# A change to a kernel

A Trainium2 kernel in Tile. Each change is traced through the code before it is run; then its result is given, and at the end why.

## The inputs

From the reference program:

~~~python
D_MODEL = 1024
BATCH = 1
SEQ = 1024
DEPTH = 2
N_MIXERS = 2
HG_HEADS = 8
HG_DK = D_MODEL // HG_HEADS
HG_DV = D_MODEL // HG_HEADS
HG_KDIM = HG_HEADS * HG_DK
HG_VDIM = HG_HEADS * HG_DV
HG_CHUNK = 64
N_HGRN = (DEPTH + 1) // 2
LRU_WIDTH = D_MODEL
LRU_BLOCKS = 4
LRU_BW = LRU_WIDTH // LRU_BLOCKS
CONV_WIDTH = 4
LRU_C = 8.0
N_LRU = DEPTH // 2
D_FF = ((8 * D_MODEL // 3 + 255) // 256) * 256
EPS = 1e-6
kernel_name = "hgrn2_rglru_interleaved_trunk"
_drawn_inputs = setup_inputs
def setup_inputs(seed: int = 0) -> dict:
    key = jax.random.key(seed)
    ks = jax.random.split(key, 24)
    f32 = jnp.float32
    D = D_MODEL
    def nrm(k, shape, fan_in):
        return jax.random.normal(k, shape, f32) * (fan_in ** -0.5)
    x = jax.random.normal(ks[0], (BATCH, SEQ, D), f32)
    norm_mix = 1.0 + 0.02 * jax.random.normal(ks[1], (DEPTH, D), f32)
    norm_ffn = 1.0 + 0.02 * jax.random.normal(ks[2], (DEPTH, D), f32)
    norm_final = 1.0 + 0.02 * jax.random.normal(ks[3], (D,), f32)
    hgrn_w_in = nrm(ks[4], (N_HGRN, D, 2 * HG_KDIM + 2 * HG_VDIM), D)
    hgrn_lb = 0.1 * jax.random.normal(ks[5], (N_HGRN + 1, HG_KDIM), f32)
    hgrn_norm = 1.0 + 0.02 * jax.random.normal(ks[6], (N_HGRN, HG_DV), f32)
    hgrn_w_out = nrm(ks[7], (N_HGRN, HG_VDIM, D), HG_VDIM)
    lru_w_in = nrm(ks[8], (N_LRU, D, 2 * LRU_WIDTH), D)
    lru_conv_w = nrm(ks[9], (N_LRU, CONV_WIDTH, LRU_WIDTH), CONV_WIDTH)
    lru_conv_b = 0.01 * jax.random.normal(ks[10], (N_LRU, LRU_WIDTH), f32)
    lru_wa = nrm(ks[11], (N_LRU, LRU_BLOCKS, LRU_BW, LRU_BW), LRU_BW)
    lru_ba = 0.01 * jax.random.normal(ks[12], (N_LRU, LRU_WIDTH), f32)
    lru_wx = nrm(ks[13], (N_LRU, LRU_BLOCKS, LRU_BW, LRU_BW), LRU_BW)
    lru_bx = 0.01 * jax.random.normal(ks[14], (N_LRU, LRU_WIDTH), f32)
    a0 = jax.random.uniform(ks[15], (N_LRU, LRU_WIDTH), f32, 0.9, 0.999)
    s = a0 ** (1.0 / LRU_C)
    lru_lambda = jnp.log(s) - jnp.log1p(-s)
    lru_w_out = nrm(ks[16], (N_LRU, LRU_WIDTH, D), LRU_WIDTH)
    ffn_w_in = nrm(ks[17], (DEPTH, D, 2 * D_FF), D)
    ffn_w_out = nrm(ks[18], (DEPTH, D_FF, D), D_FF)
    return {"x": x, "norm_mix": norm_mix, "norm_ffn": norm_ffn, "norm_final": norm_final,
            "hgrn_w_in": hgrn_w_in, "hgrn_lb": hgrn_lb, "hgrn_norm": hgrn_norm, "hgrn_w_out": hgrn_w_out,
            "lru_w_in": lru_w_in, "lru_conv_w": lru_conv_w, "lru_conv_b": lru_conv_b,
            "lru_wa": lru_wa, "lru_ba": lru_ba, "lru_wx": lru_wx, "lru_bx": lru_bx,
            "lru_lambda": lru_lambda, "lru_w_out": lru_w_out,
            "ffn_w_in": ffn_w_in, "ffn_w_out": ffn_w_out}
def setup_inputs(seed=0):
    import zlib
    import numpy as np
    out = dict(_drawn_inputs(seed))
    spreads = {}
    factors = {'norm_ffn': 2.933,
     'norm_final': 27.164,
     'hgrn_lb': 6.736,
     'hgrn_norm': 4.136,
     'lru_ba': 200.0,
     'lru_bx': 64.0,
     'lru_conv_b': 8.0,
     'lru_wa': 3.044}
    for name, (base, spread) in spreads.items():
        noise = np.random.default_rng([zlib.crc32(name.encode()), seed]).standard_normal(out[name].shape)
        drawn = base * np.exp(spread * noise) if base else spread * noise
        out[name] = __import__('jax').numpy.asarray(drawn.astype(out[name].dtype))
    for name, factor in factors.items():
        out[name] = (out[name] * factor).astype(out[name].dtype)
    return out
~~~

## The kernel

This version passes the check below.

~~~python
from contextlib import ExitStack
import concourse.bass as bass
import concourse.tile as tile
from concourse import mybir
from concourse.masks import make_identity
from concourse._compat import with_exitstack
F32 = mybir.dt.float32
F32R = mybir.dt.float32r
I32 = mybir.dt.int32
U8 = mybir.dt.uint8
AF = mybir.ActivationFunctionType
ALU = mybir.AluOpType
P = 128
H = 512
EPS = 1e-6
GELU_C = 0.7978845608028654
N_ST, N_BC, N_OUT = 7000.0, 3000.0, 1500.0
G_LV, G_PK, G_PU, G_PO, LAG = 1300.0, 1000.0, 1500.0, 5500.0, 1000.0
@with_exitstack
def tile_trunk(
    ctx: ExitStack,
    tc: tile.TileContext,
    x: bass.AP,
    norm_mix: bass.AP,
    norm_ffn: bass.AP,
    norm_final: bass.AP,
    hgrn_w_in: bass.AP,
    hgrn_lb: bass.AP,
    hgrn_norm: bass.AP,
    hgrn_w_out: bass.AP,
    lru_w_in: bass.AP,
    lru_conv_w: bass.AP,
    lru_conv_b: bass.AP,
    lru_wa: bass.AP,
    lru_ba: bass.AP,
    lru_wx: bass.AP,
    lru_bx: bass.AP,
    lru_lambda: bass.AP,
    lru_w_out: bass.AP,
    ffn_w_in: bass.AP,
    ffn_w_out: bass.AP,
    out: bass.AP,
    stop: int = 99,
):
    nc = tc.nc
    _, S, D = x.shape
    KT = D // P
    NHALF = S // H
    CPH = H // P
    DFF = ffn_w_out.shape[1]
    NH = hgrn_w_in.shape[2] // (4 * P)
    NB = lru_wa.shape[1]
    cp = ctx.enter_context(tc.tile_pool(name="const", bufs=1))
    sp = ctx.enter_context(tc.tile_pool(name="work", bufs=2))
    ps = ctx.enter_context(tc.tile_pool(name="psum", bufs=8, space=bass.MemoryType.PSUM))
    dp = ctx.enter_context(tc.tile_pool(name="spill", bufs=1, space=bass.MemoryType.DRAM))
    keep = tc.keep_in_program_order
    fix = [True]
    def ordered(f):
        def g(*args, **kwargs):
            ins = f(*args, **kwargs)
            return keep(ins) if fix[0] else ins
        return g
    tt = ordered(nc.vector.tensor_tensor)
    ts = ordered(nc.vector.tensor_scalar)
    stt = ordered(nc.vector.scalar_tensor_tensor)
    vcopy = ordered(nc.vector.tensor_copy)
    act = ordered(nc.scalar.activation)
    dma = ordered(nc.sync.dma_start)
    mm = nc.tensor.matmul
    BUFS = {"slab": 57, "raw": 3, "whi": 6, "wlo": 6, "F": 1}
    def t2k(tag, name, dtype=F32):
        return sp.tile([P, H], dtype, tag=tag, name=name, bufs=BUFS.get(tag, 2))
    def slab(name, dtype=F32):
        return t2k("slab", name, dtype)
    def psb(name):
        return ps.tile([P, H], F32, tag="p", name=name, bufs=8)
    def pe(ins):
        return keep(ins)
    ident = cp.tile([P, P], F32, name="ident")
    make_identity(nc, ident[:])
    ones = cp.tile([P, P], F32, name="ones")
    nc.vector.memset(ones[:], 1.0)
    identi = cp.tile([P, P], U8, name="identi")
    nc.vector.tensor_copy(identi[:], ident[:])
    masks = {}
    for m in (1, 2, 4, 8, 16, 32):
        mf = t2k("D", f"mf{m}")[:, :P]
        nc.gpsimd.memset(mf, 0.0)
        v = mf.rearrange("p (b h m) -> p b h m", h=2, m=m)[:, :, 1, :]
        nc.gpsimd.memset(v, 1.0)
        nb = P // (2 * m)
        nc.gpsimd.affine_select(
            out=v, in_=v, pattern=[[-2 * m, nb], [0, m]], compare_op=ALU.is_ge, fill=0.0, base=0, channel_multiplier=1
        )
        nc.gpsimd.affine_select(
            out=v, in_=v, pattern=[[2 * m, nb], [0, m]], compare_op=ALU.is_ge, fill=0.0, base=m - 1, channel_multiplier=-1
        )
        mi = cp.tile([P, P], U8, name=f"mask{m}")
        nc.gpsimd.tensor_copy(mi[:], mf)
        masks[m] = mi
    xT = [cp.tile([P, S], F32, name=f"xT{d}") for d in range(KT)]
    def half_of(d, half):
        return xT[d][:, half * H : (half + 1) * H]
    ss0 = [cp.tile([P, CPH, 2], F32, name=f"ss0_{half}") for half in range(NHALF)]
    xr = {}
    def load_x(half):
        for j in range(D // H):
            for i in range(CPH):
                t0 = half * H + i * P
                xr[half, i, j] = slab(f"xr{half}_{i}_{j}")
                dma(xr[half, i, j][:], x[0, t0 : t0 + P, j * H : (j + 1) * H])
    def turn_x(half, ds, copy):
        for d in ds:
            pt = psb(f"ptx{half}_{d}")
            dj = (d * P) % H
            for i in range(CPH):
                pe(nc.tensor.transpose(pt[:, i * P : (i + 1) * P], xr[half, i, d * P // H][:, dj : dj + P], ident[:]))
            copy(half_of(d, half), pt[:])
    def square_x(half, i, j):
        junk = t2k("A", f"junk{half}_{i}_{j}")
        act(junk[:], xr[half, i, j][:], AF.Square, accum_out=ss0[half][:, i, j : j + 1])
    def factors_x(half):
        st = sp.tile([P, CPH], F32, tag="st0", name=f"st0_{half}")
        tt(st[:], ss0[half][:, :, 0], ss0[half][:, :, 1], ALU.add)
        return rsqrt(f"n0{half}", st[:], 1.0 / D, CPH)
    def split(name, src, tag="slab", lo_engine=None):
        hi = t2k({"slab": "slab", "w": "whi"}[tag], f"hi_{name}", F32R)
        lo = t2k({"slab": "slab", "w": "wlo"}[tag], f"lo_{name}", F32R)
        act(hi[:], src, AF.Copy)
        (lo_engine.tensor_tensor if lo_engine else tt)(lo[:], src, hi[:], ALU.subtract)
        return hi, lo
    def load(name, src, shape):
        raw = sp.tile(shape, F32, tag="raw", name=f"raw_{name}", bufs=BUFS["raw"])
        dma(raw[:], src)
        return raw
    def w_cols(name, w, c0, tag="w"):
        raw = load(name, w[:, c0 : c0 + P].rearrange("(k p) f -> p k f", p=P), [P, KT, P])
        res = []
        for j in range(KT // 4):
            hi, lo = split(f"{name}_{j}", raw[:, 4 * j : 4 * j + 4, :].rearrange("p k f -> p (k f)"), tag)
            res += [(hi[:, k * P : (k + 1) * P], lo[:, k * P : (k + 1) * P]) for k in range(4)]
        return res
    def w_row(name, w, r):
        raw = load(name, w[r : r + P, :], [P, D])
        res = []
        for j in range(D // H):
            hi, lo = split(f"{name}_{j}", raw[:, j * H : (j + 1) * H], "w")
            res += [(hi[:, k * P : (k + 1) * P], lo[:, k * P : (k + 1) * P]) for k in range(4)]
        return res
    clock = [0.0]
    jobs, cores = [], []
    def step(c):
        try:
            c[1] = clock[0] + next(c[0])
        except StopIteration:
            (cores if c in cores else jobs).remove(c)
    def tick(ns):
        clock[0] += ns
        for c in jobs[:]:
            if c[1] <= clock[0]:
                step(c)
        for c in cores[:2]:
            if c[1] <= clock[0] and (c is cores[0] or cores[0][2]["tail"]):
                step(c)
    def start(gen):
        c = [gen, clock[0]]
        jobs.append(c)
        return c
    def finish(c):
        while c in jobs:
            step(c)
    def gemm(pt, ops, first=True, last=True, skip=False, ns=648):
        n = len(ops)
        for i, ((wh, wl), (xh, xl)) in enumerate(ops):
            st = (first and i == 0, last and i == n - 1)
            pe(mm(pt, wh, xh, start=st[0], stop=False, skip_group_check=skip))
            pe(mm(pt, wh, xl, start=False, stop=False, skip_group_check=skip))
            pe(mm(pt, wl, xh, start=False, stop=st[1], skip_group_check=skip))
            tick(ns)
    def rsqrt(name, src, scale, n):
        m = sp.tile([P, n], F32, tag="rs_m", name=f"rm_{name}")
        ts(m[:], src, scale, EPS, ALU.mult, ALU.add)
        yi = sp.tile([P, n], I32, tag="rs_i", name=f"ri_{name}")
        ts(yi[:], m[:].bitcast(I32), -0.5, 1597463007.0, ALU.mult, ALU.add)
        y = yi[:].bitcast(F32)
        for it in range(3):
            a = sp.tile([P, n], F32, tag="rs_a", name=f"ra_{name}_{it}")
            yn = sp.tile([P, n], F32, tag="rs_y", name=f"ry_{name}_{it}")
            tt(a[:], y, y, ALU.mult)
            stt(a[:], a[:], -0.5, m[:], ALU.mult, ALU.mult)
            stt(yn[:], a[:], 1.5, y, ALU.add, ALU.mult)
            y = yn[:]
        return y
    def norm_stats(name, half):
        acc = t2k("u", f"acc_{name}")
        act(acc[:], half_of(0, half), AF.Square)
        for d in range(1, KT):
            sq = t2k("A", f"sq_{name}_{d}")
            act(sq[:], half_of(d, half), AF.Square)
            tt(acc[:], acc[:], sq[:], ALU.add)
        yield N_ST
        st = psb(f"st_{name}")
        for i in range(CPH):
            pe(mm(st[:, i : i + 1], acc[:, i * P : (i + 1) * P], ones[:, 0:1], start=True, stop=True))
        return rsqrt(name, st[:, :CPH], 1.0 / D, CPH)
    def row_scale(name, rs):
        dg = sp.tile([P, CPH, P], F32, tag="slab", name=f"dg_{name}", bufs=BUFS["slab"])
        tt(
            dg[:],
            ident[:].unsqueeze(1).to_broadcast([P, CPH, P]),
            rs.unsqueeze(2).to_broadcast([P, CPH, P]),
            ALU.mult,
        )
        yield N_BC
        bc = psb(f"bc_{name}")
        for i in range(CPH):
            pe(mm(bc[:, i * P : (i + 1) * P], ones[:], dg[:, i, :], start=True, stop=True))
        return bc
    hn = {}
    def norm_half(name, wname, wi, half, rs=None):
        nm = f"{name}{half}"
        if rs is None:
            rs = yield from norm_stats(nm, half)
        bc = yield from row_scale(nm, rs)
        hn[half] = []
        for d in range(KT):
            h = slab(f"hf_{nm}_{d}")
            stt(h[:], half_of(d, half), pc(wname, wi * KT + d), bc[:], ALU.mult, ALU.mult)
            hi, lo = split(f"hn_{nm}_{d}", h[:], lo_engine=nc.gpsimd if d % 2 else None)
            hn[half].append((hi[:], lo[:]))
            yield 0.0
    sops = {}
    def norm_strassen(name, wname, wi, half):
        nm = f"{name}{half}"
        rs = yield from norm_stats(nm, half)
        bc = yield from row_scale(nm, rs)
        K2 = KT // 2
        def normed(d):
            h = slab(f"hs_{nm}_{d}")
            stt(h[:], half_of(d, half), pc(wname, wi * KT + d), bc[:], ALU.mult, ALU.mult)
            return h
        if half == 0:
            sops["f"] = []
            for d in range(KT):
                h = normed(d)
                sops["f"].append(h)
                key = "11" if d < K2 else "21"
                sops.setdefault(key, []).append(split(f"b_{nm}_{d}", h[:], lo_engine=nc.gpsimd if d % 2 else None))
            return
        b11, b21 = sops["f"][:K2], sops["f"][K2:]
        b12, b22, t3 = [], [], []
        sops["t2"] = []
        for j in range(K2):
            b12.append(normed(j))
            b22.append(normed(K2 + j))
            t = slab(f"t3_{nm}_{j}")
            tt(t[:], b22[j][:], b12[j][:], ALU.subtract)
            t3.append(t)
            t = slab(f"t2_{nm}_{j}")
            tt(t[:], t3[j][:], b11[j][:], ALU.add)
            sops["t2"].append(split(f"t2_{nm}_{j}", t[:], lo_engine=nc.gpsimd))
            tt(b11[j][:], b12[j][:], b11[j][:], ALU.subtract)
            tt(b21[j][:], t[:], b21[j][:], ALU.subtract)
        for k, v in (("t1", b11), ("t3", t3), ("t4", b21), ("22", b22)):
            sops[k] = [
                split(f"{k}_{nm}_{j}", v[j][:], lo_engine=nc.gpsimd if j % 3 == 1 else None) for j in range(K2)
            ]
    def hn_ops(ws, half):
        return list(zip(ws, hn[half]))
    def add_x(d, half, po):
        xs = half_of(d, half)
        tt(xs, xs, po[:], ALU.add)
    def lower_bounds():
        lbm, lb0, lb1, omlb = small("lbm"), small("lb0"), small("lb1"), small("omlb")
        tt(lbm[:], pcs("lb", 0, KT), pcs("lb", KT, KT), ALU.max)
        tt(lb0[:], pcs("lb", 0, KT), lbm[:], ALU.subtract)
        tt(lb1[:], pcs("lb", KT, KT), lbm[:], ALU.subtract)
        act(lb0[:], lb0[:], AF.Exp)
        act(lb1[:], lb1[:], AF.Exp)
        tt(lb0[:], lb0[:], lb1[:], ALU.add)
        nc.vector.reciprocal(lb0[:], lb0[:])
        tt(omlb[:], lb1[:], lb0[:], ALU.mult)
        return omlb
    def hgrn(norms, after):
        w_in, w_out = hgrn_w_in[0], hgrn_w_out[0]
        KD = NH * P
        omlb = lower_bounds()
        ats = [sp.tile([P, CPH, P], F32, tag="slab", name=f"at{i}", bufs=BUFS["slab"]) for i in range(2)]
        for a in ats:
            nc.gpsimd.memset(a[:], 0.0)
        n_at = [0]
        state = {}
        def core(h, half, hd, qt, ft, kt, gt, vt, sink, flags):
            nm = f"{h}_{half}"
            ct = lambda a, c: a[:, c * P : (c + 1) * P]
            at = ats[n_at[0] % 2]
            n_at[0] += 1
            lv = psb(f"lv0_{nm}")
            for c in range(CPH):
                pe(mm(ct(lv, c), ct(kt, c), ct(qt, c), start=True, stop=True))
            nc.vector.copy_predicated(
                at[:], identi[:].unsqueeze(1).to_broadcast([P, CPH, P]), lv[:].rearrange("p (c t) -> p c t", t=P)
            )
            qp = t2k("D", f"qp_{nm}")
            tt(qp[:], qt[:], ft[:], ALU.mult)
            yield G_LV
            Tt = t2k("F", f"T_{nm}")
            T, off, m = ft[:], 0, 1
            while m < P:
                lv = psb(f"lv{m}_{nm}")
                if m < 64:
                    for c in range(CPH):
                        pe(mm(ct(lv, c), ct(kt, c), ct(qp, c), start=True, stop=True))
                    sel = lambda a: a.rearrange("p c (b h m) -> p c b h m", h=2, m=m)[:, :, :, 1, :]
                    msk = masks[m][:].rearrange("p (b h m) -> p b h m", h=2, m=m)[:, :, 1, :]
                    msk = msk.unsqueeze(1).to_broadcast([P, CPH, P // (2 * m), m])
                else:
                    for c in range(CPH):
                        pe(
                            mm(
                                lv[0:64, c * 64 : (c + 1) * 64],
                                kt[:, c * P : c * P + 64],
                                qp[:, c * P + 64 : (c + 1) * P],
                                start=True,
                                stop=True,
                            )
                        )
                n2 = H // (2 * m)
                Tv = T.rearrange("p (n h) -> p n h", h=2)
                qv = qp[:].rearrange("p (n h m) -> p n h m", h=2, m=m)[:, :, 1, :]
                kv = kt[:].rearrange("p (n h m) -> p n h m", h=2, m=m)[:, :, 0, :]
                tt(kv, kv, Tv[:, :, 1:2].to_broadcast([P, n2, m]), ALU.mult)
                tt(qv, qv, Tv[:, :, 0:1].to_broadcast([P, n2, m]), ALU.mult)
                Tn = Tt[:, off : off + n2]
                off += n2
                tt(Tn, Tv[:, :, 0], Tv[:, :, 1], ALU.mult)
                if m < 64:
                    nc.vector.copy_predicated(sel(at[:]), msk, sel(lv[:].rearrange("p (c t) -> p c t", t=P)))
                else:
                    nc.scalar.copy(at[0:64, :, 64:P], lv[0:64, : CPH * 64].rearrange("p (c t) -> p c t", t=64))
                T, m = Tn, 2 * m
                yield G_LV
            pk = psb(f"pk_{nm}")
            for c in range(CPH):
                pe(nc.tensor.transpose(ct(pk, c), ct(kt, c), ident[:]))
            kT = slab(f"kT_{nm}")
            act(kT[:], pk[:], AF.Copy)
            yield G_PK
            pu = psb(f"pu_{nm}")
            vs = lambda c: vt[c // 2][:, (c % 2) * 2 * P + hd * P : (c % 2) * 2 * P + (hd + 1) * P]
            Ss = [state.get(h)]
            St = slab(f"S_{nm}")
            for c in range(CPH):
                pe(mm(ct(pu, c), ct(kT, c), vs(c), start=True, stop=True))
            for c in range(CPH):
                if half == NHALF - 1 and c == CPH - 1:
                    continue
                S1 = ct(St, c)
                if Ss[-1] is None:
                    nc.vector.tensor_copy(S1, ct(pu, c))
                else:
                    stt(S1, Ss[-1], T[:, c : c + 1], ct(pu, c), ALU.mult, ALU.add)
                Ss.append(S1)
            state[h] = Ss[-1]
            yield G_PU
            po = psb(f"po_{nm}")
            for c in range(CPH):
                pe(mm(ct(po, c), at[:, c, :], vs(c), start=True, stop=Ss[c] is None))
                if Ss[c] is not None:
                    pe(mm(ct(po, c), ct(qp, c), Ss[c], start=False, stop=True))
            sq = t2k("A", f"osq_{nm}")
            act(sq[:], po[:], AF.Square)
            ss = sp.tile([P, CPH], F32, tag="ss", name=f"ss_{nm}")
            nc.vector.tensor_reduce(
                ss[:], sq[:].rearrange("p (c v) -> p c v", v=P), mybir.AxisListType.X, ALU.add
            )
            rs = rsqrt(f"o{nm}", ss[:], 1.0 / P, CPH)
            on = slab(f"on_{nm}")
            tt(
                on[:].rearrange("p (c v) -> p c v", v=P),
                po[:].rearrange("p (c v) -> p c v", v=P),
                rs.unsqueeze(2).to_broadcast([P, CPH, P]),
                ALU.mult,
            )
            flags["tail"] = True
            yield G_PO
            pt = psb(f"pt_{nm}")
            for c in range(CPH):
                pe(nc.tensor.transpose(ct(pt, c), ct(on, c), ident[:]))
            og = t2k("B", f"og_{nm}")
            stt(og[:], pt[:], pc("hn", 0), gt[:], ALU.mult, ALU.mult)
            sink[half] = split(f"o{nm}", og[:])
        def silu_from(o, name, pt):
            sg = t2k("A", f"sg_{name}")
            act(sg[:], pt[:], AF.Sigmoid)
            tt(o[:], sg[:], pt[:], ALU.mult)
            return o
        def drain(n=0):
            while len(cores) > n:
                step(cores[0])
        def drain_tail(n=0):
            for c in cores[: max(len(cores) - n, 0)]:
                while c in cores and not c[2]["tail"]:
                    step(c)
        def value_weights(hp):
            c0 = 2 * KD + hp * 2 * P
            wv = []
            for j in range(2):
                raw = load(
                    f"v{hp}_{j}",
                    w_in[j * H : (j + 1) * H, c0 : c0 + 2 * P].rearrange("(k p) f -> p k f", p=P),
                    [P, KT // 2, 2 * P],
                )
                for i in range(2):
                    src = raw[:, 2 * i : 2 * i + 2, :].rearrange("p k f -> p (k f)")
                    hi, lo = split(f"v{hp}_{j}_{i}", src, "w", None if hp else nc.gpsimd)
                    wv += [(hi[:, k * 2 * P : (k + 1) * 2 * P], lo[:, k * 2 * P : (k + 1) * 2 * P]) for k in range(2)]
            return wv
        def values_start(wv, side):
            pvs = [psb(f"pv_0_0_{c2}") for c2 in range(CPH // 2)]
            for k in range(KT):
                side(k)
                (xh, xl), (wh, wl) = hn[0][k], wv[k]
                for c in range(CPH):
                    t = slice(c * P, (c + 1) * P)
                    o = pvs[c // 2][:, (c % 2) * 2 * P : (c % 2 + 1) * 2 * P]
                    pe(mm(o, xh[:, t], wh, start=k == 0 and c % 2 == 0, stop=False, skip_group_check=True))
                    pe(mm(o, xh[:, t], wl, start=False, stop=False, skip_group_check=True))
                    pe(mm(o, xl[:, t], wh, start=False, stop=k == KT - 1, skip_group_check=True))
            vt = []
            for c2 in range(CPH // 2):
                vt.append(slab(f"vt_0_0_{c2}"))
                act(vt[-1][:], pvs[c2][:], AF.Copy)
            return vt
        def values(hp, half, wv):
            vt = []
            for c2 in range(CPH // 2):
                pv = psb(f"pv_{hp}_{half}_{c2}")
                for cc in range(2):
                    t = slice((2 * c2 + cc) * P, (2 * c2 + cc + 1) * P)
                    ops = [((xh[:, t], xl[:, t]), w) for (xh, xl), w in zip(hn[half], wv)]
                    gemm(pv[:, cc * 2 * P : (cc + 1) * 2 * P], ops, ns=327)
                if c2 == 0 and hp:
                    drain_tail(1 - half)
                vt.append(slab(f"vt_{hp}_{half}_{c2}"))
                act(vt[-1][:], pv[:], AF.Copy)
            return vt
        def unit(h, half, hd, ws, vt, sink):
            wf, wq, wg = ws
            nm = f"{h}_{half}"
            pf = psb(f"pf_{nm}")
            gemm(pf[:], hn_ops(wf, half))
            drain_tail(1)
            kt = slab(f"k_{nm}")
            ft = t2k("E", f"f_{nm}")
            act(kt[:], pf[:], AF.Sigmoid, scale=-1.0)
            ts(kt[:], kt[:], omlb[:, h : h + 1], None, ALU.mult)
            ts(ft[:], kt[:], -1.0, 1.0, ALU.mult, ALU.add)
            pq = psb(f"pq_{nm}")
            gemm(pq[:], hn_ops(wq, half))
            qt = silu_from(t2k("B", f"q_{nm}"), f"q{nm}", pq)
            pg = psb(f"pg_{nm}")
            gemm(pg[:], hn_ops(wg, half))
            drain(1)
            gt = silu_from(slab(f"g_{nm}"), f"g{nm}", pg)
            flags = {"tail": False}
            cores.append([core(h, half, hd, qt, ft, kt, gt, vt, sink, flags), clock[0] + LAG, flags])
        def out_head(h, sink, ws, halves=range(NHALF)):
            for d in range(KT):
                for hf in halves:
                    while cores and hf not in sink:
                        step(cores[0])
                    po = psb(f"ho_{h}_{d}_{hf}")
                    gemm(po[:], [(ws[d], (sink[hf][0][:], sink[hf][1][:]))])
                    add_x(d, hf, po)
        def out_w(h):
            return w_row(f"ho{h}", w_out, h * P)
        todo = []
        for h in range(NH):
            hp, hd = h // 2, h % 2
            sink = {}
            if hd == 0:
                wv = value_weights(hp)
                if h == 0:
                    vts = [values_start(wv, norms[0])]
                    n1 = norms[1]()
                else:
                    vts = [values(hp, half, wv) for half in range(NHALF)]
            ws = [
                w_cols(f"{n}{h}", w_in, c0 + h * P, "slab" if h == 0 and c0 != KD else "w")
                for n, c0 in (("f", KD), ("q", 0), ("g", 3 * KD))
            ]
            fix[0] = False
            unit(h, 0, hd, ws, vts[0], sink)
            if h == 0:
                finish(n1)
                vts.append(values(hp, 1, wv))
            unit(h, 1, hd, ws, vts[1], sink)
            todo.append((h, sink))
            if 1 <= h < NH - 2:
                out_head(*todo[0], out_w(todo[0][0]))
                todo.pop(0)
        a, b, c = todo
        out_head(*a, out_w(a[0]))
        wb, wc = out_w(b[0]), out_w(c[0])
        out_head(*b, wb, [0])
        out_head(*c, wc, [0])
        n0 = start(after(0))
        out_head(*b, wb, [1])
        out_head(*c, wc, [1])
        drain()
        return [n0, start(after(1))]
    def decay_rates():
        sw, sden, ssq, sser = small("sw"), small("sden"), small("ssq"), small("sser")
        nhz, ncz = small("nhz"), small("ncz")
        lam = pcs("lam", 0, KT)
        keep(act(sw[:], lam, AF.Abs))
        act(sw[:], sw[:], AF.Exp, scale=-1.0)
        keep(ts(sden[:], sw[:], 2.0, None, ALU.add))
        nc.vector.reciprocal(sden[:], sden[:])
        tt(sw[:], sw[:], sden[:], ALU.mult)
        tt(ssq[:], sw[:], sw[:], ALU.mult)
        ts(sser[:], ssq[:], 1.0 / 17, 1.0 / 15, ALU.mult, ALU.add)
        for n in (13, 11, 9, 7, 5, 3, 1):
            tt(sser[:], sser[:], ssq[:], ALU.mult)
            ts(sser[:], sser[:], 1.0 / n, None, ALU.add)
        tt(sser[:], sser[:], sw[:], ALU.mult)
        ts(sw[:], lam, -1.0, 0.0, ALU.mult, ALU.max)
        stt(sw[:], sser[:], 2.0, sw[:], ALU.mult, ALU.add)
        ts(nhz[:], sw[:], 4.0, None, ALU.mult)
        ts(ncz[:], sw[:], -8.0, None, ALU.mult)
        return nhz, ncz
    def lru(norms, after):
        w_in, w_out = lru_w_in[0], lru_w_out[0]
        TB = lru_wa.shape[2] // P
        W = NB * TB * P
        tails, carry = {}, {}
        nhz, ncz = decay_rates()
        def conv_half(n, half, ws):
            res = []
            for i in range(TB):
                c = n * TB + i
                nm = f"{c}_{half}"
                pu = psb(f"pu_{nm}")
                gemm(pu[:], hn_ops(ws[i], half))
                uc = slab(f"uc_{nm}")
                ts(uc[:], pu[:], pc("cw", 3 * KT + c), pc("cb", c), ALU.mult, ALU.add)
                for s in (1, 2, 3):
                    w = pc("cw", (3 - s) * KT + c)
                    stt(uc[:, s:H], pu[:, 0 : H - s], w, uc[:, s:H], ALU.mult, ALU.add)
                    if half:
                        stt(uc[:, 0:s], tails[c][:, 3 - s : 3], w, uc[:, 0:s], ALU.mult, ALU.add)
                if half + 1 < NHALF:
                    tails[c] = sp.tile([P, 3], F32, tag="tail", name=f"tail_{nm}")
                    nc.vector.tensor_copy(tails[c][:], pu[:, H - 3 : H])
                res.append((uc, split(f"uc{nm}", uc[:])))
            return res
        def conv_w(n):
            return [w_cols(f"u{n * TB + i}", w_in, W + (n * TB + i) * P) for i in range(TB)]
        def gelu_w(c):
            return w_cols(f"y{c}", w_in, c * P)
        def gelu2(c, half, wy):
            nm = f"{c}_{half}"
            py = psb(f"py_{nm}")
            gemm(py[:], hn_ops(wy, half))
            y2 = slab(f"y2_{nm}")
            act(y2[:], py[:], AF.Square)
            ts(y2[:], y2[:], 0.044715, 1.0, ALU.mult, ALU.add)
            tt(y2[:], y2[:], py[:], ALU.mult)
            keep(act(y2[:], y2[:], AF.Tanh, scale=GELU_C))
            stt(y2[:], y2[:], 1.0, py[:], ALU.add, ALU.mult)
            return y2
        def recur(n, ucs, y2s):
            wab = []
            for gname, w in (("a", lru_wa[0]), ("x", lru_wx[0])):
                raw = load(f"{gname}{n}", w[n].rearrange("(k p) f -> p k f", p=P), [P, TB, TB * P])
                wab.append(split(f"{gname}{n}", raw[:].rearrange("p k f -> p (k f)"), "w"))
            res = {}
            for half in range(NHALF):
                gates, ths = [], []
                for i in range(TB):
                    c = n * TB + i
                    nm = f"{c}_{half}"
                    for gi, bname in enumerate(("ba", "bx")):
                        pg = psb(f"pg{gi}_{nm}")
                        wh, wl = wab[gi]
                        cols = [slice((k * TB + i) * P, (k * TB + i + 1) * P) for k in range(TB)]
                        us = [ucs[half][k][1] for k in range(TB)]
                        gemm(
                            pg[:],
                            [((wh[:, q], wl[:, q]), (u[0][:], u[1][:])) for q, u in zip(cols, us)],
                        )
                        g = t2k("E" if gi else "B", f"gt{gi}_{nm}")
                        keep(act(g[:], pg[:], AF.Sigmoid, bias=pc(bname, c)))
                        gates.append(g)
                for i in range(TB):
                    c = n * TB + i
                    ths.append(t2k("D", f"th_{c}_{half}"))
                    keep(act(ths[i][:], gates[2 * i][:], AF.Tanh, scale=nhz[:, c : c + 1]))
                for i in range(TB):
                    c = n * TB + i
                    r, th = gates[2 * i], ths[i]
                    keep(act(r[:], r[:], AF.Exp, scale=ncz[:, c : c + 1]))
                    stt(th[:], r[:], 1.0, th[:], ALU.add, ALU.mult)
                    ts(r[:], th[:], -1.0, 1.0, ALU.mult, ALU.add)
                    stt(th[:], r[:], 1.0, th[:], ALU.add, ALU.mult)
                for i in range(TB):
                    c = n * TB + i
                    nm = f"{c}_{half}"
                    r, ig, th = gates[2 * i], gates[2 * i + 1], ths[i]
                    uc, y2 = ucs[half][i][0], y2s[i, half]
                    keep(act(th[:], th[:], AF.Sqrt))
                    tt(ig[:], ig[:], uc[:], ALU.mult)
                    tt(th[:], th[:], ig[:], ALU.mult)
                    hs = t2k("A", f"hs_{nm}")
                    nc.vector.tensor_tensor_scan(
                        hs[:], r[:], th[:], carry[c][:] if half else 0.0, ALU.mult, ALU.add
                    )
                    if half + 1 < NHALF:
                        carry[c] = sp.tile([P, 1], F32, tag="carry", name=f"carry_{nm}")
                        nc.vector.tensor_copy(carry[c][:], hs[:, H - 1 : H])
                    stt(y2[:], hs[:], 0.5, y2[:], ALU.mult, ALU.mult)
                    res[i, half] = split(f"my{nm}", y2[:])
            return res
        def project(n, my, ws, halves=range(NHALF)):
            for d in range(KT):
                for hf in halves:
                    po = psb(f"po_l{n}_{d}_{hf}")
                    ms = [my[i, hf] for i in range(TB)]
                    gemm(po[:], [(w[d], (m[0][:], m[1][:])) for w, m in zip(ws, ms)])
                    add_x(d, hf, po)
        def project_w(n):
            return [w_row(f"lo{n}_{i}", w_out, (n * TB + i) * P) for i in range(TB)]
        finish(norms[0])
        prev = None
        for n in range(NB):
            wu = conv_w(n)
            ucs = [conv_half(n, 0, wu)]
            y2s = {}
            c0 = n * TB
            if n == 0:
                wy = gelu_w(c0)
                y2s[0, 0] = gelu2(c0, 0, wy)
                finish(norms[1])
                ucs.append(conv_half(n, 1, wu))
                y2s[0, 1] = gelu2(c0, 1, wy)
            else:
                ucs.append(conv_half(n, 1, wu))
                if n < NB - 1:
                    project(n - 1, prev, project_w(n - 1))
            for i in range(1 if n == 0 else 0, TB):
                wy = gelu_w(c0 + i)
                for half in range(NHALF):
                    y2s[i, half] = gelu2(c0 + i, half, wy)
            my = recur(n, ucs, y2s)
            if n == NB - 1:
                project(n - 1, prev, project_w(n - 1))
            prev = my
        ws = project_w(NB - 1)
        project(NB - 1, prev, ws, [0])
        n0 = start(after(0))
        project(NB - 1, prev, ws, [1])
        return [n0, start(after(1))]
    def ffn(l, norms, after):
        w_in, w_out = ffn_w_in[l], ffn_w_out[l]
        NF = DFF // P
        K2 = KT // 2
        hd = [dp.tile([P, S], F32, name=f"hd{l}_{f}") for f in range(NF)]
        flat = lambda r, j: r[:, K2 * j : K2 * (j + 1), :].rearrange("p k f -> p (k f)")
        add = nc.gpsimd.tensor_tensor
        def product(pt, name, src, op, first=True):
            hi, lo = split(name, src, "w")
            ks = [slice(k * P, (k + 1) * P) for k in range(K2)]
            ops = [((hi[:, k], lo[:, k]), (o[0][:], o[1][:])) for k, o in zip(ks, sops[op])]
            gemm(pt[:], ops, first, True, True)
        def begin(f):
            nm = f"{l}_{f}"
            rg = load(f"fg{nm}", w_in[:, f * P : (f + 1) * P].rearrange("(k p) f -> p k f", p=P), [P, KT, P])
            pa, pb = psb(f"pa_{nm}"), psb(f"pb_{nm}")
            product(pa, f"a11_{nm}", flat(rg, 0), "11")
            product(pb, f"a12_{nm}", flat(rg, 1), "21")
            c11 = t2k("A", f"c11_{nm}")
            act(c11[:], pa[:], AF.Copy)
            tt(c11[:], c11[:], pb[:], ALU.add)
            act(c11[:], c11[:], AF.Silu)
            return rg, pa, c11
        def rest(f, rg, pa, c11):
            nm = f"{l}_{f}"
            ru = load(
                f"fu{nm}", w_in[:, DFF + f * P : DFF + (f + 1) * P].rearrange("(k p) f -> p k f", p=P), [P, KT, P]
            )
            a11, a12, a21, a22 = flat(rg, 0), flat(rg, 1), flat(ru, 0), flat(ru, 1)
            s1, s2, s3 = t2k("D", f"s1_{nm}"), t2k("E", f"s2_{nm}"), t2k("F", f"s3_{nm}")
            add(s1[:], a21, a22, ALU.add)
            add(s2[:], s1[:], a11, ALU.subtract)
            add(s3[:], a11, a21, ALU.subtract)
            pc_, pd = psb(f"pc_{nm}"), psb(f"pd_{nm}")
            product(pa, f"s2_{nm}", s2[:], "t2", False)
            u2 = t2k("B", f"u2_{nm}")
            act(u2[:], pa[:], AF.Copy)
            product(pc_, f"s1_{nm}", s1[:], "t1")
            add(s2[:], a12, s2[:], ALU.subtract)
            product(pa, f"s3_{nm}", s3[:], "t3", False)
            u3 = t2k("u", f"u3_{nm}")
            act(u3[:], pa[:], AF.Copy)
            c22 = t2k("u", f"c22_{nm}")
            tt(c22[:], u3[:], pc_[:], ALU.add)
            product(pd, f"a22_{nm}", a22, "t4")
            tt(u3[:], u3[:], pd[:], ALU.subtract)
            tt(c11[:], c11[:], u3[:], ALU.mult)
            nc.sync.dma_start(hd[f][:, 0:H], c11[:])
            product(pc_, f"s4_{nm}", s2[:], "22", False)
            tt(u2[:], u2[:], pc_[:], ALU.add)
            act(u2[:], u2[:], AF.Silu)
            tt(u2[:], u2[:], c22[:], ALU.mult)
            nc.sync.dma_start(hd[f][:, H:S], u2[:])
        NJ, DG = NF // 2, KT // 2
        sub, plus = ALU.subtract, ALU.add
        ht = {}
        def h_tile(f, half):
            ht[f, half] = slab(f"ht{l}_{f}_{half}")
            keep(nc.sync.dma_start(ht[f, half][:], hd[f][:, half * H : (half + 1) * H]))
            return ht[f, half][:]
        def w_part(name, f, cols=None):
            if cols is None:
                raw = sp.tile([P, D], F32, tag="raw", name=f"raw_{name}", bufs=BUFS["raw"])
            else:
                raw = slab(f"raw_{name}")
            src = w_out[f * P : (f + 1) * P, :]
            keep(nc.sync.dma_start(raw[:], src if cols is None else src[:, cols * H : (cols + 1) * H]))
            return raw
        def pair(name, wsrc, xsrc):
            w = split(f"w{name}", wsrc, "w")
            return w, split(f"x{name}", xsrc)
        def mul(pt, ops, first=False, tiles=range(DG)):
            (wh, wl), (xh, xl) = ops
            for i in tiles:
                q = slice(i * P, (i + 1) * P)
                gemm(pt[i][:], [((wh[:, q], wl[:, q]), (xh[:], xl[:]))], first, True, True)
        def loads(r, j):
            nm = f"{l}_{r}_{j}"
            top, bot = 2 * j, 2 * j + 1
            if r == 0:
                return w_part(f"a11{nm}", top, 0), h_tile(top, 1), w_part(f"a12{nm}", bot, 0), h_tile(bot, 1)
            if r == 1:
                return w_part(f"at{nm}", top), w_part(f"a22{nm}", bot, 1), h_tile(top, 0), h_tile(bot, 0)
            if r == 2:
                return w_part(f"at{nm}", top), w_part(f"ab{nm}", bot)
            return (w_part(f"a22{nm}", bot, 1),)
        def items(r, j, ld):
            nm = f"{l}_{r}_{j}"
            top, bot = 2 * j, 2 * j + 1
            if r == 0:
                return pair(f"1{nm}", ld[0][:], ld[1]), pair(f"2{nm}", ld[2][:], ld[3])
            if r == 3:
                return pair(f"4{nm}", ld[0][:], ht[bot, 1][:]), None
            a11, a21 = ld[0][:, :H], ld[0][:, H:]
            s1, s2 = t2k("D", f"ds1{nm}"), t2k("E", f"ds2{nm}")
            if r == 1:
                a22 = ld[1][:]
                b11, b21, b12, b22 = ht[top, 1][:], ht[bot, 1][:], ld[2], ld[3]
                keep(add(s1[:], a21, a22, plus))
                keep(add(s2[:], s1[:], a11, sub))
                t2 = t2k("A", f"dt2{nm}")
                tt(b11, b12, b11, sub)
                tt(t2[:], b22, b11, sub)
                tt(b21, b21, t2[:], sub)
                return pair(f"6{nm}", s2[:], t2[:]), pair(f"5{nm}", s1[:], b11)
            a12, a22 = ld[1][:, :H], ld[1][:, H:]
            b12, b22 = ht[top, 0][:], ht[bot, 0][:]
            keep(add(s1[:], a11, a21, sub))
            keep(add(s2[:], a22, s1[:], sub))
            keep(add(s2[:], a12, s2[:], sub))
            tt(b12, b22, b12, sub)
            return pair(f"7{nm}", s1[:], b12), pair(f"3{nm}", s2[:], b22)
        def close_a(r):
            for i in range(DG):
                d, half = [(i, 1), (i, 0), (DG + i, 0), (DG + i, 1)][r]
                add_x(d, half, pa[i])
        def close_b(r):
            for i in range(DG):
                d, half = [(i, 1), (DG + i, 0), (i, 0)][r]
                add_x(d, half, pb[i])
        seq = [(r, j) for r in range(4) for j in range(NJ)]
        lds, its = {}, {}
        def ahead(n, n_ld):
            for m in range(n_ld + 1):
                if n + m < len(seq) and n + m not in lds:
                    lds[n + m] = loads(*seq[n + m])
            if n < len(seq):
                its[n] = items(*seq[n], lds[n])
        finish(norms[0])
        b0 = begin(0)
        b1 = begin(1)
        finish(norms[1])
        rest(0, *b0)
        rest(1, *b1)
        for f in range(2, NF - 1):
            rest(f, *begin(f))
        b0 = begin(NF - 1)
        for n in range(2):
            lds[n] = loads(*seq[n])
        rest(NF - 1, *b0)
        sops.clear()
        pa, pb = [[psb(f"p{n}_{l}_{i}") for i in range(DG)] for n in "ab"]
        res = []
        late = None
        ahead(0, 1)
        for n, (r, j) in enumerate(seq):
            ahead(n + 1, 1)
            ia, ib = its.pop(n)
            mul(pa, ia, n == 0)
            if late:
                rb, jb, ops = late
                mul(pb, ops, rb < 2 and jb == 0)
                if jb == NJ - 1:
                    close_b(rb)
                    if rb == 2:
                        res.append(start(after(0)))
            late = ib and (r, j, ib)
            if j == NJ - 1:
                close_a(r)
        return res + [start(after(1))]
    def final_half(half):
        stats = norm_stats(f"fin{half}", half)
        d0 = next(stats)
        for d in range(KT):
            ts(half_of(d, half), half_of(d, half), pc("fin", d), None, ALU.mult)
        yield d0
        try:
            next(stats)
        except StopIteration as e:
            rs = e.value
        for i in range(CPH):
            t0 = half * H + i * P
            ot = sp.tile([P, D], F32, tag="raw", name=f"ot{half}_{i}", bufs=BUFS["raw"])
            for g in range(KT // 4):
                pt = psb(f"ptf{half}_{i}_{g}")
                for j in range(4):
                    pe(nc.tensor.transpose(pt[:, j * P : (j + 1) * P], xT[4 * g + j][:, t0 : t0 + P], ident[:]))
                if g % 2:
                    ts(ot[:, g * H : (g + 1) * H], pt[:], rs[:, i : i + 1], None, ALU.mult)
                else:
                    act(ot[:, g * H : (g + 1) * H], pt[:], AF.Copy, scale=rs[:, i : i + 1])
            nc.sync.dma_start(out[0, t0 : t0 + P, :], ot[:])
            yield N_OUT
    def dump():
        for d in range(KT):
            nc.sync.dma_start(out[0, d * P : (d + 1) * P, :], xT[d][:])
    def nothing():
        return
        yield
    phases = [
        (hgrn, lambda hf: norm_strassen("n1", "ffn", 0, hf)),
        (lambda n, ah: ffn(0, n, ah), lambda hf: norm_half("n2", "mix", 1, hf)),
        (lru, lambda hf: norm_strassen("n3", "ffn", 1, hf)),
        (lambda n, ah: ffn(1, n, ah), final_half),
    ]
    load_x(0)
    vecs = [
        ("mix", norm_mix.rearrange("l (k p) -> (l k) p", p=P)),
        ("ffn", norm_ffn.rearrange("l (k p) -> (l k) p", p=P)),
        ("fin", norm_final.rearrange("(k p) -> k p", p=P)),
        ("lb", hgrn_lb.rearrange("l (k p) -> (l k) p", p=P)),
        ("hn", hgrn_norm.rearrange("l (k p) -> (l k) p", p=P)),
        ("cw", lru_conv_w.rearrange("j l (k p) -> (j l k) p", p=P)),
        ("cb", lru_conv_b.rearrange("l (k p) -> (l k) p", p=P)),
        ("ba", lru_ba.rearrange("l (k p) -> (l k) p", p=P)),
        ("bx", lru_bx.rearrange("l (k p) -> (l k) p", p=P)),
        ("lam", lru_lambda.rearrange("l (k p) -> (l k) p", p=P)),
    ]
    rows = t2k("F", "rows")[:, :P]
    nrows = sum(v.shape[0] for _, v in vecs)
    col = {}
    r0 = 0
    for name, v in vecs:
        dma(rows[r0 : r0 + v.shape[0], :], v)
        col[name] = r0
        r0 += v.shape[0]
    for j in range(D // H):
        for i in range(CPH):
            square_x(0, i, j)
    turn_x(0, range(KT // 2), vcopy)
    turn_x(0, range(KT // 2, KT), lambda o, i: act(o, i, AF.Copy))
    rs0 = factors_x(0)
    prm_ps = psb("prm_ps")
    pe(nc.tensor.transpose(prm_ps[:, :nrows], rows[:nrows, :], ident[:nrows, :nrows]))
    prm = cp.tile([P, P], F32, name="prm")
    vcopy(prm[:, :nrows], prm_ps[:, :nrows])
    def pc(name, i):
        return prm[:, col[name] + i : col[name] + i + 1]
    def pcs(name, i, n):
        return prm[:, col[name] + i : col[name] + i + n]
    def small(name, n=KT):
        return cp.tile([P, n], F32, name=name)
    norm0 = norm_half("n0", "mix", 0, 0, rs0)
    next(norm0)
    def first_half(k):
        if k == 0:
            load_x(1)
        next(norm0, None)
        square_x(1, k % CPH, k // CPH)
    def second_half():
        def job():
            for d in range(KT):
                turn_x(1, [d], vcopy if d % 2 else lambda o, i: act(o, i, AF.Copy))
                yield 0.0
            yield from norm_half("n0", "mix", 0, 1, factors_x(1))
        return start(job())
    norms = [first_half, second_half]
    for i, (ph, ah) in enumerate(phases):
        if i == stop:
            dump()
            return
        norms = ph(norms, ah if i + 1 != stop else (lambda hf: nothing()))
    for n in norms:
        finish(n)
_INS = [
    "x", "norm_mix", "norm_ffn", "norm_final", "hgrn_w_in", "hgrn_lb", "hgrn_norm", "hgrn_w_out",
    "lru_w_in", "lru_conv_w", "lru_conv_b", "lru_wa", "lru_ba", "lru_wx", "lru_bx", "lru_lambda",
    "lru_w_out", "ffn_w_in", "ffn_w_out",
]
_OUTS = [((1, 1024, 1024), "float32")]
def kernel(**inputs):
    import numpy as _np
    import concourse.bacc as _bacc
    import concourse.tile as _tile
    from concourse import mybir as _mybir
    from concourse.bass_utils import run_bass_kernel_spmd as _run
    nc = _bacc.Bacc("TRN2", target_bir_lowering=False, num_devices=1)
    arrays, args = {}, []
    for name in _INS:
        a = _np.ascontiguousarray(inputs[name])
        arrays[f"in_{name}_dram"] = a
        args.append(nc.dram_tensor(f"in_{name}_dram", a.shape, _mybir.dt.from_np(a.dtype), kind="ExternalInput").ap())
    for i, (shape, dtype) in enumerate(_OUTS):
        dt = _mybir.dt.from_np(_np.dtype(dtype))
        args.append(nc.dram_tensor(f"out_{i}_dram", shape, dt, kind="ExternalOutput").ap())
    with _tile.TileContext(nc) as tc:
        tile_trunk(tc, *args)
    r = _run(nc, [arrays], core_ids=[0])
    return r.results[0]["out_0_dram"]
~~~

## The check

Each version is built for the chip and then run in the instruction-level simulator with its race detector on. The run must end, and the outputs must be finite and agree with the reference within bounds. A version can fail by a data race, a semaphore race, a deadlock, NaN or inf, wrong values, a read of memory that it has not written, or a refusal by the build. The simulator fills memory that was never written with NaN and refuses most reads of bytes that still belong to an earlier tile. Tile gives a tile its slot at its first write; tiles of one tag take their slots in the order in which the code first writes them, while other ready work may be reordered; a deadlock over slots is found when the kernel is built. The race detector takes semaphore waits and drains, with what follows from them, as order. Queue order serves between TensorE's matmuls and transposes, except in the row-tile case below; on another engine it does not order a compute instruction's write after an earlier compute instruction's read, whatever the distance. It also counts as data races, when nothing orders them, two engines on one PSUM bank and 32-partition quadrant, reads included; two matmuls from different row tiles of one tiling mode into one bank and quadrant; and two Pool instructions in which different Q7 cores both read or both write the same 16 partitions, the cores being counted from each operand's start partition. A wait on an engine's compute instruction covers its earlier compute instructions. Most reads of SBUF or PSUM bytes last written under another tensor's name are refused, padding included.

## Change 1, to the kernel above

~~~diff
--- before.py
+++ after.py
@@ -14,7 +14,7 @@
 H = 512
 EPS = 1e-6
 GELU_C = 0.7978845608028654
-N_ST, N_BC, N_OUT = 7000.0, 3000.0, 1500.0
+N_SQ, N_BC, N_OUT = 1400.0, 3000.0, 1500.0
 G_LV, G_PK, G_PU, G_PO, LAG = 1300.0, 1000.0, 1500.0, 5500.0, 1000.0
 @with_exitstack
 def tile_trunk(
@@ -134,18 +134,18 @@
         raw = sp.tile(shape, F32, tag="raw", name=f"raw_{name}", bufs=BUFS["raw"])
         dma(raw[:], src)
         return raw
-    def w_cols(name, w, c0, tag="w"):
+    def w_cols(name, w, c0, tag="w", lo_engine=None):
         raw = load(name, w[:, c0 : c0 + P].rearrange("(k p) f -> p k f", p=P), [P, KT, P])
         res = []
         for j in range(KT // 4):
-            hi, lo = split(f"{name}_{j}", raw[:, 4 * j : 4 * j + 4, :].rearrange("p k f -> p (k f)"), tag)
+            hi, lo = split(f"{name}_{j}", raw[:, 4 * j : 4 * j + 4, :].rearrange("p k f -> p (k f)"), tag, lo_engine)
             res += [(hi[:, k * P : (k + 1) * P], lo[:, k * P : (k + 1) * P]) for k in range(4)]
         return res
-    def w_row(name, w, r):
+    def w_row(name, w, r, lo_engine=None, tag="w"):
         raw = load(name, w[r : r + P, :], [P, D])
         res = []
         for j in range(D // H):
-            hi, lo = split(f"{name}_{j}", raw[:, j * H : (j + 1) * H], "w")
+            hi, lo = split(f"{name}_{j}", raw[:, j * H : (j + 1) * H], tag, lo_engine)
             res += [(hi[:, k * P : (k + 1) * P], lo[:, k * P : (k + 1) * P]) for k in range(4)]
         return res
     clock = [0.0]
@@ -193,16 +193,23 @@
             y = yn[:]
         return y
     def norm_stats(name, half):
-        acc = t2k("u", f"acc_{name}")
-        act(acc[:], half_of(0, half), AF.Square)
-        for d in range(1, KT):
+        st = psb(f"st_{name}")
+        for d in range(KT):
             sq = t2k("A", f"sq_{name}_{d}")
             act(sq[:], half_of(d, half), AF.Square)
-            tt(acc[:], acc[:], sq[:], ALU.add)
-        yield N_ST
-        st = psb(f"st_{name}")
-        for i in range(CPH):
-            pe(mm(st[:, i : i + 1], acc[:, i * P : (i + 1) * P], ones[:, 0:1], start=True, stop=True))
+            yield N_SQ
+            for i in range(CPH):
+                first = d == 0 and i == 0
+                pe(
+                    mm(
+                        st[:, i : i + 1],
+                        sq[:, i * P : (i + 1) * P],
+                        ones[:, 0:1],
+                        start=first,
+                        stop=d == KT - 1,
+                        skip_group_check=True,
+                    )
+                )
         return rsqrt(name, st[:, :CPH], 1.0 / D, CPH)
     def row_scale(name, rs):
         dg = sp.tile([P, CPH, P], F32, tag="slab", name=f"dg_{name}", bufs=BUFS["slab"])
@@ -557,9 +564,9 @@
                 res.append((uc, split(f"uc{nm}", uc[:])))
             return res
         def conv_w(n):
-            return [w_cols(f"u{n * TB + i}", w_in, W + (n * TB + i) * P) for i in range(TB)]
+            return [w_cols(f"u{n * TB + i}", w_in, W + (n * TB + i) * P, "w", nc.gpsimd) for i in range(TB)]
         def gelu_w(c):
-            return w_cols(f"y{c}", w_in, c * P)
+            return w_cols(f"y{c}", w_in, c * P, "w", nc.gpsimd)
         def gelu2(c, half, wy):
             nm = f"{c}_{half}"
             py = psb(f"py_{nm}")
@@ -575,7 +582,7 @@
             wab = []
             for gname, w in (("a", lru_wa[0]), ("x", lru_wx[0])):
                 raw = load(f"{gname}{n}", w[n].rearrange("(k p) f -> p k f", p=P), [P, TB, TB * P])
-                wab.append(split(f"{gname}{n}", raw[:].rearrange("p k f -> p (k f)"), "w"))
+                wab.append(split(f"{gname}{n}", raw[:].rearrange("p k f -> p (k f)"), "w", nc.gpsimd))
             res = {}
             for half in range(NHALF):
                 gates, ths = [], []
@@ -627,11 +634,11 @@
             for d in range(KT):
                 for hf in halves:
                     po = psb(f"po_l{n}_{d}_{hf}")
-                    ms = [my[i, hf] for i in range(TB)]
+                    ms = [my[i, hf] for i in range(len(ws))]
                     gemm(po[:], [(w[d], (m[0][:], m[1][:])) for w, m in zip(ws, ms)])
                     add_x(d, hf, po)
-        def project_w(n):
-            return [w_row(f"lo{n}_{i}", w_out, (n * TB + i) * P) for i in range(TB)]
+        def project_w(n, tag="w"):
+            return [w_row(f"lo{n}_{i}", w_out, (n * TB + i) * P, nc.gpsimd, tag) for i in range(TB)]
         finish(norms[0])
         prev = None
         for n in range(NB):
@@ -647,20 +654,27 @@
                 y2s[0, 1] = gelu2(c0, 1, wy)
             else:
                 ucs.append(conv_half(n, 1, wu))
+                wy = gelu_w(c0)
+                for half in range(NHALF):
+                    y2s[0, half] = gelu2(c0, half, wy)
                 if n < NB - 1:
-                    project(n - 1, prev, project_w(n - 1))
-            for i in range(1 if n == 0 else 0, TB):
+                    ws = project_w(n - 1)
+                    project(n - 1, prev, ws, [0])
+                    project(n - 1, prev, ws, [1])
+            for i in range(1, TB):
                 wy = gelu_w(c0 + i)
                 for half in range(NHALF):
                     y2s[i, half] = gelu2(c0 + i, half, wy)
+            if n == NB - 1:
+                wl = project_w(n, "slab")
             my = recur(n, ucs, y2s)
-            if n == NB - 1:
-                project(n - 1, prev, project_w(n - 1))
-            prev = my
-        ws = project_w(NB - 1)
-        project(NB - 1, prev, ws, [0])
+            if n < NB - 1:
+                prev = my
+        ws = project_w(NB - 2)
+        project(NB - 2, prev, ws, [0])
+        project(NB - 1, my, wl, [0])
         n0 = start(after(0))
-        project(NB - 1, prev, ws, [1])
+        project(NB - 1, {**prev, **{(TB + i, hf): m for (i, hf), m in my.items()}}, ws + wl, [1])
         return [n0, start(after(1))]
     def ffn(l, norms, after):
         w_in, w_out = ffn_w_in[l], ffn_w_out[l]
@@ -823,15 +837,9 @@
                 close_a(r)
         return res + [start(after(1))]
     def final_half(half):
-        stats = norm_stats(f"fin{half}", half)
-        d0 = next(stats)
+        rs = yield from norm_stats(f"fin{half}", half)
         for d in range(KT):
             ts(half_of(d, half), half_of(d, half), pc("fin", d), None, ALU.mult)
-        yield d0
-        try:
-            next(stats)
-        except StopIteration as e:
-            rs = e.value
         for i in range(CPH):
             t0 = half * H + i * P
             ot = sp.tile([P, D], F32, tag="raw", name=f"ot{half}_{i}", bufs=BUFS["raw"])
~~~

### Trace

1. The diff, hunk by hunk.
 - Constants: `N_ST` gives way to `N_SQ = 1400.0`.
 - `w_cols`, `w_row`: new argument `lo_engine`, and in `w_row` also `tag`, passed to `split`; these touch tags `whi`/`wlo` or `slab`.
 - `norm_stats`: the `acc` tile (tag `u`) is gone. One PSUM bank `st` is opened first. For each of 8 `d`, a tag `A` tile `sq` is written, the generator yields `N_SQ`, and four one-column matmuls read `sq`.
 - `conv_w`, `gelu_w`, `recur`: the lo subtraction moves to Pool.
 - `project`, `project_w`: the number of `ms` follows `len(ws)`; rows may go into `slab`.
 - The `lru` loop: the first gelu moves ahead of `project`. The last two projections are merged for half 1, with `wl` in `slab`.
 - `final_half`: it delegates to `norm_stats`, and the scaling by `fin` follows the statistics.

2. PSUM flags in `norm_stats`. Do the four columns accumulate properly with one start? At d=0, i=0, `start=first` clears the bank's bits and sets column 0. At d=0, i=1..3 the bits of columns 1 to 3 are clear, so those matmuls overwrite. From d=1 to d=7 every bit is set, so they add. The Trainium skill's PSUM page describes this idiom: start only on the first matmul in a bank, with disjoint columns. Each output covers 128 partitions, so no quadrant is partly written. `rsqrt` reads after d=7. This closes as correct arithmetic.

3. Pool operands. `lo_engine.tensor_tensor(lo, src, hi, subtract)` takes `raw` and `hi` from SBUF and writes SBUF `lo`. PSUM is not involved, so the skill's ban on Pool touching PSUM is not met. `hi` is written by `act` and `raw` by DMA before the read, and both are tracked tiles. This closes.

4. Tag `A` slots. `BUFS` has no `A`, so `BUFS.get(tag,2)` gives 2 slots. Before the change, all eight `sq` tiles were written and consumed by Vector within one generator step, ahead of any yield. Now each `sq` has its matmuls after `yield N_SQ`, and the later `sq` tiles are first written in later steps. Other code that takes `A` can fall between two of them. The users of `A` that may run meanwhile are `c11` in `ffn.begin`, `osq` and `sg` in `hgrn`, `hs` in `lru`, and `dt2` in `ffn.items`.

5. The start of `ffn(0)`. `hgrn` returns `[n0, start(after(1))]`, where `after` is `norm_strassen("n1", ...)`. `finish(norms[0])` steps only the first job; `norm_strassen` calls no `tick`, so job 1 has not been stepped when `b0 = begin(0)` begins. Its due time equals the clock, so the first tick steps it.

6. Ticks of `begin(0)` and `begin(1)`. `product` passes K2 = 4 operand pairs to `gemm`, and each pair calls `tick(648)`. Two products per `begin` give 8 ticks, so the two `begin` calls give 16 ticks.
 - Tick 1, clock +648: step 1 opens `st` and writes `sq_0`; due time is 648 + 1400 = 2048.
 - Tick 4, clock +2592: the `sq_0` matmuls are issued and `sq_1` is written; due time is 3992.
 - Tick 7, clock +4536: `sq_1` is consumed and `sq_2` is written; due time is 5936.
 - After tick 8: `begin(0)` writes `c11_0` in tag `A`. `sq_2` holds the other slot until its matmuls.
 - Tick 10, clock +6480: the `sq_2` matmuls are issued, and `sq_3` takes the freed slot.
 - Tick 13 gives `sq_4`, and tick 16 gives `sq_5` (clock +10368).
 - After tick 16: `begin(1)` writes `c11_1`.
 The order of first writes in tag `A` is therefore sq_0, sq_1, sq_2, c11_0, sq_3, sq_4, sq_5, c11_1, sq_6, sq_7.

7. Can `c11_1` obtain a slot? `c11_0` holds one and `sq_5` the other. The `sq_5` matmuls are issued in `finish(norms[1])`, after the matmuls of `begin(1)` in PE order. Those need `sops["11"]` and `sops["21"]` of half 0, which are already finished, so nothing there waits on `c11_1`. PE reaches the `sq_5` matmuls, the slot is released, and `c11_1` takes it. No stall arises yet.

8. Can `sq_6` obtain a slot? The two holders are now `c11_0` and `c11_1`. Each lives until `tt(c11[:], c11[:], u3[:], ALU.mult)` and `nc.sync.dma_start(hd[f][:, 0:H], c11[:])` in `rest`. The code order is `finish(norms[1])`, then `rest(0, *b0)`, `rest(1, *b1)`. In `rest(0)`, `u3` is copied from `pa` after `product(pa, f"s2_{nm}", s2[:], "t2", False)`. `sops["t2"]` comes from `t3` and `b12`, that is from `normed(j)` of half 1, which reads `bc`. `bc` needs `rs`, which needs `st` complete through d=7, hence `sq_6`. The cycle is: `sq_6` waits for a `c11` release, the release waits for `t2`, and `t2` waits for `sq_6`.

9. Could a different order avoid it? If `sq_6` were first written before `c11_1`, the loop would open, but tiles of one tag are first written in code order, and `c11_1` stands before `sq_6`. The tick count is fixed Python arithmetic, so hardware timing cannot change the placement. Finishing the statistics before `c11_1` would need `sq_7` written by tick 16; its step would fall on tick 22. The cycle therefore holds on every schedule.

10. Earlier places. Does the overlap in `hgrn` stall before this? `n0 = start(after(0))` runs beside `out_head`. There `osq` takes one `A` slot and is released by Vector's reduce, while `sq` takes the other. No two tiles are held across a dependency on the job, so this closes. The first-phase norm uses `factors_x`, not `norm_stats`, and is unaffected.

11. Remaining places. In `lru`, `finish(norms[1])` comes before `recur`, the first user of `A` there (`hs`), so that norm is not blocked. `project(NB - 1, {**prev, ...}, ws + wl, [1])` has four weights and keys 0..3 with TB = 2, which match. `wl` takes 8 slabs after the last gelu reader of `hn`, so those slots come free. `final_half` takes the statistics before scaling `xT`, so it still squares unscaled values. `ffn(1)` repeats the cycle of step 8.

12. Weighing. The arithmetic of the new accumulation and the Pool operands hold. The certain fault is the two-slot tag `A`: `c11_0` and `c11_1` stay live while `sq_6` is needed to produce what frees them. The forecast is a slot deadlock, found when the kernel is built.

Verdict before the run: it deadlocks (chance of passing: 3 in 100).

### Result

The version deadlocked.

~~~text
DeadlockException: Deadlock detected!
Tile hi_s1_0_1_6414 (needed by I-6416, InstActivation from kernel.py::61) is waiting for a slot of tag 'whi' of pool 'work' (bufs=6); all of that tag's slots are held by hi_a22_0_0_6347, hi_s1_0_0_6310, hi_s2_0_0_6292, hi_s2_0_1_6396, hi_s3_0_0_6327, hi_s4_0_0_6366.
Tile sq_n11_6_6124 (needed by I-6125, InstActivation from kernel.py::61) is waiting for a slot of tag 'A' of pool 'work' (bufs=2); all of that tag's slots are held by c11_0_0_6058, c11_0_1_6116.
Tile raw_fg0_3_6634 (needed by I-6635, InstDMACopy from kernel.py::61) is waiting for a slot of tag 'raw' of pool 'work' (bufs=3); all of that tag's slots are held by raw_fg0_2_6490, raw_fu0_1_6386, raw_fu0_2_6530.
Tile s3_0_2_6534 (needed by I-6537, InstTensorTensor from kernel.py::711) is waiting for a slot of tag 'F' of pool 'work' (bufs=1); all of that tag's slots are held by s3_0_1_6390.
If the tiles on a line above must be live at the same time, raise bufs= for their tag or give some of them another tag.
  line 948, in kernel: with _tile.TileContext(nc) as tc:
~~~

## Trying a fix

Step 8 found this fault: `sq_n11_6_6124` waits for tag `A` (bufs=2), held by `c11_0_0_6058` and `c11_0_1_6116`. The `whi`, `raw` and `F` lines are work stalled behind it. The squares need slots outside `A`; tag `u`, vacated by `acc`, has them.

~~~diff
--- before.py
+++ after.py
@@ -196,5 +196,5 @@
         st = psb(f"st_{name}")
         for d in range(KT):
-            sq = t2k("A", f"sq_{name}_{d}")
+            sq = t2k("u", f"sq_{name}_{d}")
             act(sq[:], half_of(d, half), AF.Square)
             yield N_SQ
~~~

Tag `u` is otherwise taken only by `u3` and `c22` in `rest`, after both norms finish. Each job holds one live square, so two slots suffice even for two jobs, and no space is added. The hidden risk is `slab`: the last gelu reaches 32+12+4+8 = 56 of 57, and `wl` comes after `hn` is dead. `st` adds one PSUM bank, opened only after `pb` closes. Passing is likely. Chance of passing: 88 in 100.

The patched version passed the check.

The pass confirms that squares in tag `u` end the deadlock; the patched version was not run on a chip. It cures the fault and gives up no part of the change; the printed code shows no other place to mend.

"`st` adds one PSUM bank, opened only after `pb` closes" is false: the earlier `norm_stats` also used `psb(f"st_{name}")`, and `st` of half 1 is first written on tick 4, before `pb` of `begin(0)`.

## Why change 1 failed

The deciding rule is the check's own: tiles of one tag are first written in code order. A tile whose release depends on a later tile of its tag therefore needs enough slots for both.

Before the change, all squares were made and added before the only yield in `norm_stats`, so no `c11` could come between two of them.

On a chip. The build stops while the instructions are being ordered, so no program exists and nothing reaches a chip.

The trace in hindsight. Step 8 decided it, naming the waiting tile and both holders.

Step 4, "all eight `sq` tiles", is miscounted: the old loop was `range(1, KT)`, so seven, with the first square in `acc`. Its list of users of `A` that may run meanwhile is also too wide: only `c11` and `osq` can. The calls to `unit` (`sg`) and `recur` (`hs`) and the `r == 1` items (`dt2`) all come before such a job starts or after it finishes.

Step 8, "comes from `t3` and `b12`", is wrong: `t2` is `t3` plus `b11`, and `b12` enters only through `t3`. The dependency on half 1 stands.

Step 9, "the loop would open", is false: with `sq` 6 ahead of `c11_1`, `sq` 7 would still come after it and meet both holders.

The tick counts of step 6 recompute correctly. The message bears out that both `c11` tiles come before `sq` 6 in `A`; no run isolated the repeat in `ffn(1)` claimed in step 11.

To carry over. When a generator gains yields between first writes of a tag with few slots, list what the interleaved code takes from that tag, and check whether those holders need the generator's own result before they are released.
